# A change to a kernel

A Trainium2 kernel in Tile. Each change is traced through the code before it is run; then its result is given, and at the end why.

## The inputs

From the reference program:

~~~python
D_MODEL = 1024
BATCH = 1
SEQ = 256
DEPTH = 1
RET_HEADS = 4
RET_V_DIM = D_MODEL // 2 // RET_HEADS
RET_QK_DIM = RET_V_DIM // 2
RET_CHUNK = 128
ATT_HEAD_DIM = 64
ATT_HEADS = D_MODEL // 2 // ATT_HEAD_DIM
DILATED_CONFIGS = ((128, 1), (512, 4), (2048, 16))
N_EXPERTS = 16
EC_CAPACITY_FACTOR = 2
D_FF_EXPERT = 2048
RET_QK_W = RET_HEADS * RET_QK_DIM
RET_V_W = RET_HEADS * RET_V_DIM
ATT_W = ATT_HEADS * ATT_HEAD_DIM
MIX_WIDTH = RET_V_W + ATT_W
IN_PROJ_WIDTH = 2 * RET_QK_W + 2 * RET_V_W + 3 * ATT_W
RMS_EPS = 1e-6
GN_EPS = 1e-5
MASK_VALUE = -1e30
DEPTH_2 = 2
POOL_GROUPS = 4
POOL_GROUP_DIM = 128
POOL_WIDTH = POOL_GROUPS * POOL_GROUP_DIM
POOL_WINDOWS = (2, 4, 8, 16)
LRU_HEADS = 10
LRU_HEAD_DIM = 128
LRU_WIDTH = LRU_HEADS * LRU_HEAD_DIM
CONV_WIDTH = 4
LRU_C = 8.0
D_FF = 2816
EPS = 1e-6
IN_WIDTH = POOL_WIDTH + 2 * LRU_WIDTH + 2 * D_MODEL
_drawn_inputs = setup_inputs
def setup_inputs(seed=0):
    out = dict(first_inputs(seed))
    for name, value in second_inputs(seed + 1).items():
        if name != "x":
            out[name + "_2"] = value
    return out
def setup_inputs(seed=0):
    import zlib
    import numpy as np
    out = dict(_drawn_inputs(seed))
    spreads = {}
    factors = {'g_pre_mix': 3.035,
     'g_post_ffn': 8.0,
     'norm_ffn1_2': 5.054,
     'norm_mix_2': 3.944,
     'pool_b_2': 51.052,
     'conv_b_2': 3.479,
     'lru_b_a_2': 49.927,
     'lru_b_x_2': 38.147,
     'norm_ffn2_2': 5.966,
     'final_norm_2': 8.734}
    for name, (base, spread) in spreads.items():
        noise = np.random.default_rng([zlib.crc32(name.encode()), seed]).standard_normal(out[name].shape)
        drawn = base * np.exp(spread * noise) if base else spread * noise
        out[name] = __import__('jax').numpy.asarray(drawn.astype(out[name].dtype))
    for name, factor in factors.items():
        out[name] = (out[name] * factor).astype(out[name].dtype)
    return out
~~~

## The kernel

This version passes the check below. Parts that the changes do not touch are left out, as marked.

~~~python
import math
from contextlib import ExitStack
import concourse.bass as bass
import concourse.tile as tile
from concourse import mybir
from concourse.masks import make_identity
F32 = mybir.dt.float32
F32R = mybir.dt.float32r
I32 = mybir.dt.int32
AF = mybir.ActivationFunctionType
OP = mybir.AluOpType
AX = mybir.AxisListType
PSUM = bass.MemoryType.PSUM
P = 128
# ... lines 15 to 23 stand in the diff
    return slice(t * P, (t + 1) * P)
class K:
    def __init__(s, ctx, tc):
        s.ctx, s.tc, s.nc = ctx, tc, tc.nc
        s.cp = ctx.enter_context(tc.tile_pool(name="const", bufs=1))
        s.ring = ctx.enter_context(tc.tile_pool(name="ring", bufs=RA))
        s.ringb = None
        s.after = s.behind = s.front = s.pin = None
        s.nunit = s.npiece = 0
        s.ps = ctx.enter_context(tc.tile_pool(name="ps", bufs=2, space=PSUM))
        s.ident = s.cp.tile([P, P], F32, name="ident")
        make_identity(tc.nc, s.ident)
        s.mhalf = s.cp.tile([P, 1], F32, name="mhalf")
# ... lines 37 to 53 stand in the diff
        return t
    def split(s, src, eng=None):
        shape = list(src.shape)
        n = math.prod(shape[1:])
        t = s.wp.tile([P, 2, n], F32R, tag="w", name="hl")
        if len(shape) == 3:
            t = t.rearrange("p i (a b) -> p i a b", a=shape[1])
        a = s.nc.scalar.activation(t[:, 0], src, AF.Copy)
        b = (eng or s.nc.vector).tensor_tensor(t[:, 1], src, t[:, 0].bitcast(F32), OP.subtract)
        if s.after:
            for i, j in zip((a, b), s.after):
                s.queue(i, j)
        s.parts = (a, b)
        return t[:, 0], t[:, 1]
    def queue(s, ins, behind):
        s.tc.add_manual_dep(ins.ins, behind.ins.name, mybir.DependencyInfo(mybir.DependencyClass.NoSync, mybir.DependencyReason.DATA))
    def mm3(s, out, st, mv, start, stop):
# ... lines 71 to 102 stand in the diff
        nc.vector.tensor_scalar(q, y, v, y, OP.mult, OP.mult)
        nc.vector.tensor_scalar(q, q, -0.5, 1.5, OP.mult, OP.add)
        return y, q
    def log1p(s, p, e, z, z2, q):
        V = s.nc.vector
# ... lines 108 to 118 left out
    def load_rows(s, group, eng):
        rows = s.pd.tile([P, P], F32, tag="rows", name="rows", bufs=2)
        r = 0
        for _, v in group:
            yield rows, eng.dma_start(rows[r:r + v.shape[0], :], v)
            r += v.shape[0]
    def cols(s, group, rows, name):
        nc = s.nc
        res = {}
        n = sum(v.shape[0] for _, v in group)
        pt = s.bank("tr")
        nc.tensor.transpose(pt[:, :n], rows[:n, :], s.ident[:n, :n])
# ... lines 131 to 133 left out
        for k, v in group:
            res[k] = c[:, r:r + v.shape[0]]
            r += v.shape[0]
        return res
    def consts(s):
        nc = s.nc
        V = nc.vector
# ... lines 141 to 166 left out
    def mod_bank(s, I, i):
        pt = s.bank("up")
        for u in range(4):
            w = s.unit(I["w_ada"][0, u * 256:(u + 1) * 256, i * D:(i + 1) * D].rearrange("(a p) n -> p a n", p=P))
            for a in range(2):
                for n in range(2):
                    r = 32 * (2 * a + n)
                    s.nc.tensor.matmul(pt[r:r + 32, :], s.cb[:, 2 * u + a, :], w[:, a, half(n)], start=u == 0, stop=u == 3)
# ... lines 175 to 177 left out
    def mod_cols(s, I, i):
        V = s.nc.vector
        m = s.mod_bank(I, i)
        tp = s.bank("tr", (4, P))
        for j in range(4):
            s.nc.tensor.transpose(tp[:, j, :], m[:, tok(j)], s.ident)
        mc = s.sm.tile([P, 2, 4], F32, tag="mc", name="mc", bufs=4)
        v = tp.rearrange("p j (a n r) -> p a n j r", a=2, n=2)[:, :, :, :, 0]
# ... lines 186 to 188 left out
    def pieces(s, src):
        sh = list(src.shape)
        if len(sh) == 3:
            m = 512 // sh[2]
            vs = [src[:, i:i + m, :] for i in range(0, sh[1], m)]
        else:
            vs = [src[:, i:i + 512] for i in range(0, sh[1], 512)]
        res = []
        for v in vs:
            t = s.wp.tile([P, 2, 512], F32R, tag="w", name="hl")
            if len(sh) == 3:
                t = t.rearrange("p i (a b) -> p i a b", a=v.shape[1])
            s.nc.scalar.activation(t[:, 0], v, AF.Copy)
            s.npiece += 1
            eng = s.nc.gpsimd if s.npiece % PM == 0 else s.nc.vector
            eng.tensor_tensor(t[:, 1], v, t[:, 0].bitcast(F32), OP.subtract)
            res.append((t[:, 0], t[:, 1]))
        return res
    def mod_row(s, I, i, acc, eng):
        s.nc.gpsimd.memset(acc, 0.0)
        eng.dma_start(acc[0:1, :], I["b_ada"][0:1, i * D:(i + 1) * D])
    def mod_unit(s, I, i, u, acc, first):
        w = s.unit(I["w_ada"][0, u * 256:(u + 1) * 256, i * D:(i + 1) * D].rearrange("(a p) n -> p a n", p=P))
        for a in range(2):
            c = s.sc[:, 2 * u + a:2 * u + a + 1]
            if first and u + a == 0:
                s.nc.vector.tensor_scalar(acc, w[:, a, :], c, None, OP.mult)
            else:
                s.nc.vector.scalar_tensor_tensor(acc, w[:, a, :], c, acc, OP.mult, OP.add)
    def mod_sum_cols(s, i, acc):
        pt = s.bank("acc", (KT, 2))
        for k in range(KT):
            s.nc.tensor.matmul(pt[:, k, :], acc[:, tok(k)], s.one[:, :2], start=True, stop=True)
# ... lines 222 to 224 left out
    def mod_sum_rows(s, acc, out):
        for n in range(2):
            pt = s.bank("acc")
            s.nc.tensor.matmul(pt, s.one, acc[:, half(n)], start=True, stop=True)
            s.nc.vector.tensor_tensor(out[:, half(n)], pt, out[:, half(n)], OP.mult)
# ... lines 230 to 236 stand in the diff
        for n in range(2):
            nc.vector.tensor_scalar(xn[:, half(n)], x[:, t, half(n)], y, q, OP.mult, OP.mult)
        return xn
    def residual(s, t, x, src, g, y):
        nc = s.nc
        p = s.pa.tile([P, D], F32, tag="xn", name="p", bufs=2)
        for n in range(2):
            nc.vector.tensor_tensor(p[:, half(n)], src[n], g[:, half(n)], OP.mult)
# ... lines 245 to 254 stand in the diff
        return out
    def first(s, I, mid):
        nc, tc = s.nc, s.tc
        V, A, G, T = nc.vector, nc.scalar, nc.gpsimd, nc.tensor
        pa, pd, pe, sm = s.pa, s.pd, s.pe, s.sm
        x = s.cp.tile([P, 2, D], F32, name="x")
        rows = s.rows
        for t in range(2):
            nc.sync.dma_start(x[:, t, :], I["x"][0, tok(t), :])
        group = [(n, rows(I[n])) for n in ("c", "g_pre_mix", "g_pre_ffn", "b_ada")]
        c0 = s.cols(group, [r for r, _ in s.load_rows(group, A)][0], "cols0")
        s.bada = c0["b_ada"]
        lg = sm.tile([P, 8], F32, name="lg", bufs=1)
        for i, n in enumerate(("ret_decay_fwd", "ret_decay_bwd")):
# ... lines 269 to 277 left out
        xn = [s.norm_rows(t, x) for t in range(2)]
        xT = []
        for k in range(0, KT, 2):
            pt = s.bank("acc", (2, S))
            for j in range(2):
                for t in range(2):
                    T.transpose(pt[:, j, tok(t)], xn[t][:, tok(k + j)], s.ident)
            xT.append(pt)
# ... lines 286 to 291 left out
        for k in range(KT):
            src = xT[k // 2][:, k % 2, :]
            A.activation(h[0][:, k, :S], src, AF.Identity, scale=am[:, k:k + 1])
            V.scalar_tensor_tensor(h[1][:, k, :S], src, am[:, k:k + 1], h[0][:, k, :S].bitcast(F32), OP.mult, OP.subtract)
# ... lines 296 to 299 left out
        unit = lambda c: s.unit(wv[:, :, c * S:(c + 1) * S])
        def chan(u, j, n):
            pt = s.bank("up")[:, :n]
            for q, w in enumerate(s.pieces(u[:, :, tok(j)])):
                for k in range(4):
                    kk = 4 * q + k
                    s.mm3(pt, (w[0][:, k, :], w[1][:, k, :]), (h[0][:, kk, :n], h[1][:, kk, :n]), kk == 0, kk == KT - 1)
            return pt
        us = {c: unit(c) for c in (10, 11, 6, 8)}
        for q, c in enumerate((10, 11)):
            pt = s.bank("up", (2, S))
            ws = s.pieces(us[c])
            for t in range(2):
                for k in range(KT):
                    w = ws[k // 2]
                    s.mm3(pt[:, t, :], (h[0][:, k, tok(t)], h[1][:, k, tok(t)]), (w[0][:, k % 2, :], w[1][:, k % 2, :]), k == 0, k == KT - 1)
            A.activation(av[:, :, q * S:(q + 1) * S], pt, AF.Copy)
# ... lines 317 to 327 left out
        for hd in range(4):
# ... lines 329 to 336 left out
        def shift(c):
# ... lines 338 to 344 left out
            tp = s.bank("tr", (2, P))
# ... lines 346 to 382 left out
        def att_b(p):
            for i in range(2):
                w = att[p][i]
                tp = s.bank("tr", (2, S))
# ... lines 387 to 400 left out
        mv = sm.tile([P, 8, 2], F32, name="mv", bufs=1)
        prs = {}
        def ret_a(p):
# ... lines 404 to 408 left out
            for i in range(2):
                pr = prs[2 * p + i] = s.tmp()
                V.tensor_tensor(pr, dk[:, 2 * p + i, :], pts[i].rearrange("p s t -> p (s t)"), OP.mult)
        def ret_v(hd, v):
            tp = s.bank("tr", (2, P))
# ... lines 414 to 416 left out
        def ret_b(hd):
            py = s.bank("acc", (2, P))
            pr = prs[hd].rearrange("p (s t) -> p s t", s=2)
# ... lines 420 to 500 left out
        acc = s.accs()
        def mmo(k, ws, first, last, ts=(0, 1)):
# ... lines 503 to 513 left out
        pt = s.bank("up", (16,))
        wrs = sm.tile([P, 16], F32, name="wrs", bufs=1)
        V.tensor_reduce(wrs, wr.rearrange("p k e -> p e k"), AX.X, OP.add)
        T.matmul(pt, one, wrs, start=True, stop=True)
# ... lines 518 to 529 left out
        ws = [s.pieces(wu[1][:, k, :]) for k in range(2)]
# ... lines 531 to 566 left out
        xs = [pa.tile([P, D], F32, tag="xn", name="xs", bufs=2) for t in range(2)]
        for n in range(2):
            for t in range(2):
                o = half(n)
                s.queue(A.activation(xs[t][:, o], x[:, t, o], AF.Identity, scale=y2[t]), s.exp)
                A.activation(xh[:, t, o], xs[t][:, o], AF.Copy)
                G.tensor_tensor(xl[:, t, o], xs[t][:, o], xh[:, t, o].bitcast(F32), OP.subtract)
# ... lines 574 to 583 left out
        pt = s.bank("tr")
        for t in range(2):
            T.transpose(pt[:, t * ne:(t + 1) * ne], ce[:, t * P:(t + 1) * P], s.ident[:ne, :ne])
# ... lines 587 to 590 left out
        for e in (slice(0, 1), slice(1, ne)):
# ... lines 592 to 597 left out
        def gather(k, n, pt, dst):
            for t in range(2):
                sl = sall[:, t, :n].rearrange("p e c -> p (e c)")
                T.matmul(pt, xh[:, t, tok(k)], sl, start=t == 0, stop=False)
                T.matmul(pt, xl[:, t, tok(k)], sl, start=False, stop=t == 1)
            s.xev = V.tensor_scalar(dst, pt, af[:, k:k + 1], bf[:, k:k + 1], OP.mult, OP.add)
        def gather0(k):
            gather(k, 1, s.bank("tr")[:, :32], x0[:, k, :])
        def gathers(k):
            gather(k, ne, s.bank("acc"), xe[k // 2][:, k % 2, :])
        gf = t4("ya", (D,))
        def later():
            row = pa.tile([P, D], F32, tag="xn", name="row", bufs=2)
            s.queue(nc.sync.dma_start(row[0:1, :], I["b_ada"][0:1, 5 * D:]), s.udma)
            s.queue(nc.sync.dma_start(row[32:33, :], I["g_post_ffn"]), s.udma)
            yield [flat(n)[:, t, :].bitcast(F32) for t, n in enumerate(("hh", "hl"))]
            for n in range(2):
                pt = s.bank("tr")
                T.matmul(pt, one[32:33, :], row[32:33, half(n)], start=True, stop=True)
                V.tensor_copy(gf[:, half(n)], pt)
                pt = s.bank("tr")
                T.matmul(pt, one, accm[5][:, half(n)], start=True, stop=False)
                T.matmul(pt, one[0:1, :], row[0:1, half(n)], start=False, stop=True)
                V.tensor_tensor(gf[:, half(n)], pt, gf[:, half(n)], OP.mult)
            yield
        def extra(pool, tag, n, **kw):
            def load(v):
                m = 2048 // n
                us = []
                for q in range(n):
                    u = pool.tile([P, m], F32, tag=tag, name="wx", **kw)
                    s.udma = nc.sync.dma_start(u, v[:, q * m:(q + 1) * m])
                    us += [u[:, g * 512:(g + 1) * 512] for g in range(m // 512)]
                return us
            return load
        more = [extra(pe, "dk", 1), extra(pe, "yg", 1), extra(s.wp, "w", 2), extra(s.wp, "w", 2), extra(pa, "xn", 2, bufs=2)]
# ... lines 634 to 649 stand in the diff
        return x, end
    def experts(s, I, x0, xe, gts, gather0, gathers, later, mid, more):
        nc = s.nc
        V, A, T = nc.vector, nc.scalar, nc.tensor
        pa = s.pa
        NE = gts.shape[2]
        for e in range(NE):
            ec = slice(e * 32, e * 32 + 32)
            gu = [s.bank("acc") for _ in range(2)]
            for k in range(KT):
# ... lines 660 to 665 left out
                for i, w in enumerate(("w_gate_e", "w_up_e")):
                    n = 2 * k + i - RA - RB
                    v = I[w][0, e, tok(k), :]
                    if e == 0 and 0 <= n < len(more):
                        u = more[n](v)
                    else:
                        u = s.unit(v)
                        u = [u[:, g * 512:(g + 1) * 512] for g in range(4)]
                    for g in range(4):
                        T.matmul(gu[i][32 * g:32 * g + 32, :], xk, u[g], start=k == 0, stop=k == KT - 1)
# ... lines 676 to 679 left out
            if e == 1:
                steps = later()
                ye = next(steps)
            elif e == 2:
                next(steps)
            elif e:
# ... lines 686 to 690 left out
            pt = s.bank("tr", (4, P))
            for j in range(4):
                T.transpose(pt[:, j, :], h[:, tok(j)], s.ident)
            ht = s.tmp().rearrange("p (j c) -> p j c", j=4)
            A.activation(ht, pt, AF.Copy)
            if e == NE - 1:
                py = s.accs()
                for t in range(2):
                    for n in range(2):
                        T.matmul(py[t][n], s.ident, ye[t][:, half(n)], start=True, stop=False)
            pt = s.bank("tr")
            for t in range(2):
                gr = s.sm.tile([P, 4, 32], F32, tag="gr", name="gr", bufs=2)
                a = V.tensor_copy(gr, gts[:, t, e:e + 1, :].to_broadcast([P, 4, 32]))
                if e == 0:
                    s.queue(a, s.xev)
                T.transpose(pt[:, tok(t)], gr.rearrange("p a b -> p (a b)"), s.ident)
            gT = s.sm.tile([P, S], F32, tag="gT", name="gT", bufs=2)
# ... lines 709 to 730 stand in the diff
                    T.matmul(pt, gT[:, tok(t)], pr[:, half(n)], start=True, stop=True)
                    if e == 0:
# ... lines 733 to 745 stand in the diff
    def work(s, tag, shape=(S,), dt=F32):
        bufs = {"a": 10, "e": 10, "v": 4, "th": 2, "uc": 5, "gw": 4, "t": 1, "ug": 1}[tag]
        return s.mp.tile([P, *shape], dt, tag=tag, name=tag, bufs=bufs)
    def hilo(s, src):
        hi, lo = s.work("a", dt=F32R), s.work("e", dt=F32R)
        s.nc.scalar.activation(hi, src, AF.Copy)
        s.nc.vector.tensor_tensor(lo, src, hi.bitcast(F32), OP.subtract)
# ... lines 753 to 779 stand in the diff
        stage.load(h)
# ... lines 781 to 816 stand in the diff
        nc.gpsimd.iota(ri, pattern=[[1, 16]], base=1, channel_multiplier=0)
        s.rc = s.cp.tile([P, 16], F32, name="rc")
        nc.vector.tensor_copy(s.rc, ri)
        nc.vector.reciprocal(s.rc, s.rc)
    def lru_consts(s, lam):
        nc = s.nc
        n = lam.shape[1]
        a, e, z, z2, p, q = [s.sm.tile([P, n], F32, name=f"lc{i}", bufs=1) for i in range(6)]
        V = nc.vector
# ... lines 826 to 836 left out
class FFN:
    def __init__(self, s, x, g, wup, wdn, late=False):
        self.late = late
        self.s, self.x, self.g, self.wdn = s, x, g, wdn
        self.F = wdn.shape[0]
        self.NC = self.F // S
        self.wv = wup.rearrange("(k p) f -> p k f", p=P)
    def units(self, c):
# ... lines 845 to 851 stand in the diff
        self.g0 = [(s.work("a", dt=F32R), s.work("e", dt=F32R)) for j in range(2)]
    def split0(self, q, behind=(), eng=None):
        s = self.s
        self.w0[q // 2].append(s.split(self.us[q // 2][:, 4 * (q % 2):4 * (q % 2) + 4, :], eng))
        for i, j in zip(s.parts, behind):
# ... lines 857 to 869 stand in the diff
        for j in range(2):
            g = self.g0[j]
            nc.scalar.activation(g[0][:, tok(t)], pt[:, j, :], AF.Copy)
            nc.vector.tensor_tensor(g[1][:, tok(t)], pt[:, j, :], g[0][:, tok(t)].bitcast(F32), OP.subtract)
    def up(self, c):
        s, nc = self.s, self.s.nc
        us = self.units(c)
        res = []
        for j in range(2):
# ... lines 879 to 884 stand in the diff
            res.append(s.hilo(sg))
        return res
    def dunit(self, c):
        u = self.s.unit(self.wdn[c * S:(c + 1) * S, :].rearrange("(j p) n -> p j n", p=P))
        return [self.s.split(u[:, j, :]) for j in range(2)]
    def run(self):
        s = self.s
        NC = self.NC
        self.acc = s.accs()
        prev = self.g0
        for c in range(1, NC):
            s.after = self.after if c == 1 else None
            gs = self.up(c)
            if c < NC - 1:
                w = self.dunit(c - 1)
                for j in range(2):
# ... lines 901 to 916 stand in the diff
        self.wv = w_in.rearrange("(k p) f -> p k f", p=P)
    def in_unit(self, o):
        return self.s.unit(self.wv[:, :, o:o + S])
    def load(self, h):
        s, V = self.s, self.s.nc.vector
        self.h = h
        self.w0 = [self.gw(c) for c in range(2)]
        self.hb = s.sm.tile([P, 2, self.H], F32, tag="hb", name="hb", bufs=1)
        V.tensor_scalar(self.hb[:, 0, :], self.ba, 0.5, None, OP.mult)
        V.tensor_scalar(self.hb[:, 1, :], self.bx, 0.5, None, OP.mult)
        m = s.hp.tile([P, 2, D], F32, tag="m", name="m")
        self.m = [m[:, t, :] for t in range(2)]
    def gw(self, c):
        u = self.in_unit(self.NPO + 2 * self.NLR + c * S)
# ... lines 931 to 941 stand in the diff
        return pt
    def pool_tile(self, u, j, gi):
        s = self.s
        V, A, G = s.nc.vector, s.nc.scalar, s.nc.gpsimd
        W = 2 << gi
        pt = self.proj(u, j)
        up = s.work("uc", (16 + S,))
        G.memset(up[:, 0:16], 0.0)
        A.activation(up[:, 16:], pt, AF.Copy)
        cur = up
        for b in range(gi + 1):
            nx = s.work("uc", (16 + S,))
            sh = 1 << b
            lo = 2 * sh - 1
            G.tensor_tensor(nx[:, lo:], cur[:, lo:], cur[:, lo - sh:16 + S - sh], OP.add)
            cur = nx
        po = s.work("v")
        G.tensor_tensor(po[:, :W], cur[:, 16:16 + W], s.rc[:, :W], OP.mult)
        G.tensor_tensor(po[:, :W], po[:, :W], up[:, 16:16 + W], OP.subtract)
        V.scalar_tensor_tensor(po[:, W:], cur[:, 16 + W:], 1.0 / W, up[:, 16 + W:], OP.mult, OP.subtract)
        self.po[gi] = po
    def pool_out(self, gi):
        s = self.s
        V, po = s.nc.vector, self.po[gi]
        pg = s.bank("tr")[:, :S]
        s.nc.tensor.matmul(pg, self.pwt[:, gi, :], po, start=True, stop=True)
        V.tensor_scalar(po, pg, self.pool_b[:, gi:gi + 1], self.pool_sc[:, gi:gi + 1], OP.add, OP.mult)
        return s.hilo(po)
    def lru_tile(self, u, j, hd):
        s = self.s
        pt = self.proj(u, j)
        uc = self.uc[hd] = s.work("uc", (16 + S,))
        s.nc.gpsimd.memset(uc[:, 12:16], 0.0)
        s.nc.scalar.activation(uc[:, 16:], pt, AF.Copy)
    def conv(self, hd):
        s = self.s
        V, A = s.nc.vector, s.nc.scalar
        c = self.uc[hd]
        col = lambda ap: ap[:, hd:hd + 1]
        v = s.work("v")
# ... lines 982 to 985 left out
    def gates(self, hd):
        s = self.s
        V, A, v = s.nc.vector, s.nc.scalar, self.v[hd]
        col = lambda ap: ap[:, hd:hd + 1]
        pg = s.bank("tr", (2, S))
        th = s.work("th", (2, S))
        for i in range(2):
            s.nc.tensor.matmul(pg[:, i, :], self.gwt[hd][:, i, :], v, start=True, stop=True)
        for i in range(2):
            A.activation(th[:, i, :], pg[:, i, :], AF.Tanh, scale=0.5, bias=self.hb[:, i, hd:hd + 1])
        tt = self.tall[:, hd, :]
        A.activation(tt, th[:, 0, :], AF.Tanh, scale=col(self.l2), bias=col(self.l2))
        aa = s.work("a")
        A.activation(aa, th[:, 0, :], AF.Exp, scale=col(self.l4), bias=col(self.l4))
        V.scalar_tensor_tensor(aa, aa, 1.0, tt, OP.add, OP.mult)
        V.tensor_scalar(aa, aa, -1.0, 1.0, OP.mult, OP.add)
        e = s.work("e")
# ... lines 1003 to 1005 left out
    def side(self, x):
        self.credit += x
        while self.credit >= 0.5 and self.todo:
            f, hd = self.todo[0]
            if self.uc[hd] is None:
# ... lines 1011 to 1014 left out
    def glog(self, c):
        s = self.s
        w = self.gw(c)
        pt = s.bank("up", (2, S))
        for t in range(2):
            s.rowmm(pt[:, t, :], t, self.h, w)
        return pt
    def run(self):
        s, nc, H = self.s, self.s.nc, self.H
        V, A, G = nc.vector, nc.scalar, nc.gpsimd
        m = self.m
        self.uc, self.L = [None] * H, [None] * H
        self.v, self.po = [None] * H, [None] * 4
        self.todo, self.credit = [(self.conv, 0)], 0.0
        for hd in range(H):
            self.todo += ([(self.conv, hd + 1)] if hd + 1 < H else []) + [(self.gates, hd)]
        self.tall = s.work("t", (H, S))
        ug = s.work("ug", (H, S))
        self.gwt = []
        pw = []
        for c in range(2):
            s.after = self.after if c == 0 else None
            u = self.in_unit(c * S)
            if c == 0:
                self.pwt = s.work("th", (4, P))
                nc.sync.dma_start(self.pwt, self.pool_w.rearrange("g c d -> c g d"))
            for j in range(2):
                self.pool_tile(u, j, 2 * c + j)
                if c == 1:
                    pw.append(self.pool_out(j))
        s.after = None
# ... lines 1046 to 1058 stand in the diff
                A.activation(ug[:, 2 * c + j, :], self.proj(u, j), AF.Copy)
                self.side(RATE)
            if c == 0:
                acc = s.accs()
                for b in range(2):
                    u = s.unit(self.w_pup[b * S:(b + 1) * S, :].rearrange("(j p) n -> p j n", p=P))
                    for j in range(2):
                        gi = 2 * b + j
                        s.tokmm(acc, pw[gi], s.split(u[:, j, :]), gi == 0, gi == 3)
                for t in range(2):
                    V.scalar_tensor_tensor(m[t][:, half(0)], m[t][:, half(0)], 1.0, acc[t][0], OP.add, OP.mult)
        self.side(100)
        for c in (2, 3):
            pt = self.glog(c)
            for t in range(2):
# ... lines 1074 to 1080 stand in the diff
        for hd in range(H):
            tt, aa, e = self.L[hd]
            V.tensor_tensor(e, tt, e, OP.mult)
            V.tensor_tensor_scan(tt, aa, e, 0.0, OP.mult, OP.add)
            V.tensor_tensor(tt, ug[:, hd, :], tt, OP.mult)
            yl.append(s.hilo(tt))
# ... lines 1087 to 1095 stand in the diff
                A.activation(yall[:, t, 2 * n:2 * n + 2, :].rearrange("p c f -> p (c f)"), acc[t][n], AF.Copy)
        out = s.accs()
        def merge(c):
            pt = self.glog(4 + c)
# ... lines 1100 to 1128 stand in the diff
        return end, upd
def launch(tc, I, out):
    nc = tc.nc
    with ExitStack() as ctx:
        s = K(ctx, tc)
        def rows(ap):
            if len(ap.shape) == 3:
                ap = ap.rearrange("a b c -> a (b c)")
            if len(ap.shape) == 2:
# ... lines 1138 to 1140 left out
        with ExitStack() as c1:
            s.wp = c1.enter_context(tc.tile_pool(name="wpa", bufs=4))
            s.pe = c1.enter_context(tc.tile_pool(name="pe", bufs=1))
            s.pd = c1.enter_context(tc.tile_pool(name="pd", bufs=1))
            s.ringb = c1.enter_context(tc.tile_pool(name="ringb", bufs=RB))
            s.sm = c1.enter_context(tc.tile_pool(name="small1", bufs=4))
            s.pa = c1.enter_context(tc.tile_pool(name="pa", bufs=1))
            cols = {}
            def consts():
# ... lines 1150 to 1153 left out
                for g in groups:
                    for r, a in s.load_rows(g, nc.sync):
                        s.queue(a, s.udma)
                        yield
                    crow.append(r)
                yield
                for i, g in enumerate(groups):
# ... lines 1161 to 1165 left out
            x, end = s.first(I, mid)
            end(0)()
            add = end(1)
            s.ringb = None
# ... lines 1170 to 1174 left out
        for l in range(2):
            stages += [
                FFN(s, x, W("norm_ffn1", l), W("ffn1_w_up", l), W("ffn1_w_down", l), l == 0),
                Mixer(s, x, W("norm_mix", l), W("w_in", l), W("pool_w", l), C("pool_b", 4, l), C("pool_scale", 4, l),
                      W("w_pool_up", l), C("conv_w", 40, l).rearrange("p (k h) -> p k h", k=4), C("conv_b", 10, l),
                      W("lru_w_a", l), C("lru_b_a", 10, l), W("lru_w_x", l), C("lru_b_x", 10, l), l2[:, l * 10:(l + 1) * 10],
# ... lines 1181 to 1187 stand in the diff
        fn = s.work("ug", (D,))
        nc.sync.dma_start(fn, s.bcast(I["final_norm_2"], D))
        s.tail_out(x, end, upd, fn, out)
_INS = ["x", "c", "w_ada", "b_ada", "g_pre_mix", "g_post_mix", "g_pre_ffn", "g_post_ffn", "w_in", "ret_decay_fwd",
# ... lines 1192 to 1195 left out
def kernel(**inputs):
# ... lines 1197 to 1201 left out
    for name in _INS:
        a = np.ascontiguousarray(inputs[name])
        arrays[f"in_{name}_dram"] = a
        aps[name] = nc.dram_tensor(f"in_{name}_dram", a.shape, mybir.dt.from_np(a.dtype), kind="ExternalInput").ap()
    out = nc.dram_tensor("out_0_dram", (1, S, D), F32, kind="ExternalOutput").ap()
# ... lines 1207 to 1210 left out
~~~

## The check

Each version is built for the chip and then run in the instruction-level simulator with its race detector on. The run must end, and the outputs must be finite and agree with the reference within bounds. A version can fail by a data race, a semaphore race, a deadlock, NaN or inf, wrong values, a read of memory that it has not written, or a refusal by the build. The simulator fills memory that was never written with NaN and refuses most reads of bytes that still belong to an earlier tile. Tile gives a tile its slot at its first write; tiles of one tag take their slots in the order in which the code first writes them, while other ready work may be reordered; a deadlock over slots is found when the kernel is built.

## Change 1, to the kernel above

~~~diff
--- before.py
+++ after.py
@@ -15,9 +15,10 @@
 D = 1024
 KT = 8
 S = 256
-RA, RB = 6, 5
+RA, RB = 5, 6
 RATE = 0.5
 PM = 4
+EA, EB = 6, 7
 def half(n):
     return slice(n * 512, (n + 1) * 512)
 def tok(t):
@@ -37,17 +38,20 @@
         s.nc.vector.memset(s.mhalf, -0.5)
     def unit(s, view, t=None):
         r = s.ring
-        if s.ringb is not None and s.nunit % (RA + RB) % 2:
+        if s.ringb is not None and s.nunit % (RA + RB) % 2 == (RA > RB):
             r = s.ringb
         if t is None:
             s.nunit += 1
             t = r.tile([P, 2048], F32, tag="w", name="w")
-        if len(view.shape) == 3:
+        if len(view.shape) == 4:
+            t = t.rearrange("p (a b c) -> p a b c", a=view.shape[1], b=view.shape[2])
+        elif len(view.shape) == 3:
             a, b = view.shape[1:]
             t = t[:, : a * b].rearrange("p (a b) -> p a b", a=a)
         else:
             t = t[:, : view.shape[1]]
-        s.udma = s.nc.sync.dma_start(t, view)
+        for i in range(view.shape[1]) if len(view.shape) == 4 else (slice(None),):
+            s.udma = s.nc.sync.dma_start(t[:, i], view[:, i])
         if s.front:
             s.queue(s.udma, s.front)
             s.front = None
@@ -71,32 +75,42 @@
         mm = s.nc.tensor.matmul
         a = mm(out, st[0], mv[0], start=start, stop=False)
         mm(out, st[0], mv[1], start=False, stop=False)
-        mm(out, st[1], mv[0], start=False, stop=stop)
+        s.mm = mm(out, st[1], mv[0], start=False, stop=stop)
         if s.behind:
             s.queue(a, s.behind)
     def bank(s, tag, shape=(512,)):
         return s.ps.tile([P, *shape], F32, tag=tag, name=tag, bufs=4 if tag == "acc" else 2)
     def accs(s):
         return [[s.bank("acc") for n in range(2)] for t in range(2)]
-    def tokmm(s, acc, st, w, first, last, ts=(0, 1)):
-        for n in range(2):
+    def tokmm(s, acc, st, w, first, last, ts=(0, 1), ns=(0, 1)):
+        for n in ns:
             for t in ts:
                 s.mm3(acc[t][n], (st[0][:, tok(t)], st[1][:, tok(t)]), (w[0][:, half(n)], w[1][:, half(n)]), first, last)
+    def finish(s, acc, t, pairs, a, b):
+        ops = [(g[j], w[j]) for g, w in pairs for j in range(2)]
+        for i in range(a, b):
+            n, k = divmod((0, 1, 4, 2, 5, 3, 6, 7)[i], 4)
+            s.tokmm(acc, *ops[k], False, k == 3, (t,), (n,))
     def chanmm(s, out, w, h):
         for k in range(KT):
             s.mm3(out, (w[0][:, k, :], w[1][:, k, :]), (h[0][:, k, :], h[1][:, k, :]), k == 0, k == KT - 1)
     def rowmm(s, out, t, h, ws, k0=0, k1=KT):
+        mm = s.nc.tensor.matmul
         for k in range(k0, k1):
-            w = ws[k // 4]
-            s.mm3(out, (h[0][:, k, tok(t)], h[1][:, k, tok(t)]), (w[0][:, k % 4, :], w[1][:, k % 4, :]), k == 0, k == KT - 1)
+            for i in range(2):
+                a = mm(out, h[0][:, k, tok(t)], ws[k // 4][i][:, k % 4, :], start=k + i == 0, stop=False)
+                if s.behind:
+                    s.queue(a, s.behind)
+        for k in range(k0, k1):
+            s.mm = mm(out, h[1][:, k, tok(t)], ws[k // 4][0][:, k % 4, :], start=False, stop=k == KT - 1)
     def rstd(s, ss, n, eps, behind=None):
         nc = s.nc
         v = s.sm.tile([P, 1], F32, tag="v", name="v")
         a = nc.vector.tensor_scalar(v, ss[:, 0:1], 1.0 / n, eps, OP.mult, OP.add)
+        for i in range(1, ss.shape[1]):
+            a = nc.vector.scalar_tensor_tensor(v, ss[:, i:i + 1], 1.0 / n, v, OP.mult, OP.add)
         if behind:
             s.queue(a, behind)
-        for i in range(1, ss.shape[1]):
-            nc.vector.scalar_tensor_tensor(v, ss[:, i:i + 1], 1.0 / n, v, OP.mult, OP.add)
         y = s.sm.tile([P, 1], F32, tag="y", name="y")
         s.pow = nc.gpsimd.tensor_tensor(y, v, s.mhalf, OP.pow)
         q = s.sm.tile([P, 1], F32, tag="q", name="q")
@@ -230,7 +244,7 @@
     def norm_rows(s, t, x):
         nc = s.nc
         xn = s.pa.tile([P, D], F32, tag="xn", name="xn", bufs=2)
-        ss = s.sm.tile([P, 2], F32, tag="ss", name="ss")
+        ss = s.sm.tile([P, 3], F32, tag="ss", name="ss")
         for n in range(2):
             nc.scalar.activation(xn[:, half(n)], x[:, t, half(n)], AF.Square, accum_out=ss[:, n:n + 1])
         y, q = s.rstd(ss, D, 1e-6)
@@ -245,10 +259,10 @@
         for n in range(2):
             nc.vector.scalar_tensor_tensor(x[:, t, half(n)], p[:, half(n)], y, x[:, t, half(n)], OP.mult, OP.add)
     def rms(s, src, out=None, behind=None):
-        ss = s.sm.tile([P, 2], F32, tag="ss", name="ss")
+        ss = s.sm.tile([P, 3], F32, tag="ss", name="ss")[:, :len(src)]
         junk = s.tmp()
-        for n in range(2):
-            s.nc.scalar.activation(junk, src[n], AF.Square, accum_out=ss[:, n:n + 1])
+        for n, i in enumerate(src):
+            s.nc.scalar.activation(junk[:, :i.shape[1]], i, AF.Square, accum_out=ss[:, n:n + 1])
         y, q = s.rstd(ss, D, 1e-6, behind)
         out = y if out is None else out
         s.nc.vector.tensor_tensor(out, y, q, OP.mult)
@@ -634,16 +648,16 @@
         ye = s.experts(I, x0, xe, gts, gather0, gathers, later, mid, more)
         yx = s.cp.tile([P, 2], F32, name="yx")
         def end(t):
-            src = ye[t]
-            y = s.rms(src, yx[:, t:t + 1], s.pin)
-            for n in range(2):
-                a = V.tensor_tensor(src[n], src[n], gf[:, half(n)], OP.mult)
-                if s.pin:
+            src, bank = ye[t]
+            y = s.rms([i for i, _ in src], yx[:, t:t + 1], s.pin)
+            for n, (i, o) in enumerate(src):
+                a = V.tensor_tensor(i, i, gf[:, o], OP.mult)
+                if s.pin and n:
                     s.queue(a, s.pin)
             def add():
-                for n in range(2):
-                    o = x[:, t, half(n)]
-                    s.pin = V.scalar_tensor_tensor(o, src[n], y, o, OP.mult, OP.add)
+                for i in range(2):
+                    o = x[:, t, half(i)]
+                    s.pin = V.scalar_tensor_tensor(o, bank[i], y, o, OP.mult, OP.add)
                     if t:
                         s.queue(s.pin, s.xs)
             return add
@@ -709,22 +723,31 @@
             A.activation(gT, pt[:, :S], AF.Copy)
             dn = [s.bank("up") for _ in range(2)]
             wd = I["w_down_e"][0, e].rearrange("(g j p) n -> p j g n", g=4, p=P)
-            def down(n, j, u):
+            def down(n, j, u, c=slice(0, 512)):
                 for g in range(4):
-                    T.matmul(dn[n][32 * g:32 * g + 32, :], ht[:, j, 32 * g:32 * g + 32], u(g), start=j == 0, stop=j == 3)
+                    T.matmul(dn[n][32 * g:32 * g + 32, c], ht[:, j, 32 * g:32 * g + 32], u(g), start=j == 0, stop=j == 3)
             pr = pa.tile([P, D], F32, tag="xn", name="pr", bufs=2)
             if e < NE - 1:
                 for j in range(4):
                     us = [s.unit(wd[:, j, 2 * q:2 * q + 2, :]) for q in range(2)]
                     for n in range(2):
                         down(n, j, lambda g: us[g // 2][:, g % 2, half(n)])
+                A.activation(pr[:, half(0)], dn[0], AF.Copy)
+                V.tensor_copy(pr[:, half(1)], dn[1])
             else:
-                for n in range(2):
-                    for j in range(4):
-                        u = s.unit(wd[:, j, :, half(n)])
-                        down(n, j, lambda g: u[:, g, :])
-            A.activation(pr[:, half(0)], dn[0], AF.Copy)
-            V.tensor_copy(pr[:, half(1)], dn[1])
+                res = [([], py[t]) for t in range(2)]
+                for n, c in ((0, slice(0, 512)), (1, slice(0, 256)), (1, slice(256, 512))):
+                    w = c.stop - c.start
+                    o = slice(n * 512 + c.start, n * 512 + c.stop)
+                    m = 512 // w
+                    for j in range(0, 4, m):
+                        u = s.unit(wd[:, j:j + m, :, o])
+                        for i in range(m):
+                            down(n, j + i, lambda g: u[:, i, g, :], c)
+                    V.tensor_copy(pr[:, o], dn[n][:, c])
+                    for t in range(2):
+                        T.matmul(py[t][n][:, c], gT[:, tok(t)], pr[:, o], start=False, stop=True)
+                        res[t][0].append((py[t][n][:, c], o))
             def fin(t, e=e, gT=gT, pr=pr):
                 for n in range(2):
                     pt = s.bank("tr")
@@ -733,13 +756,10 @@
                         V.tensor_copy(ye[t][:, half(n)], pt)
                     else:
                         V.tensor_tensor(ye[t][:, half(n)], ye[t][:, half(n)], pt, OP.add)
-        for n in range(2):
-            for t in range(2):
-                T.matmul(py[t][n], gT[:, tok(t)], pr[:, half(n)], start=False, stop=True)
-        return py
+        return res
     def open2(s):
         ctx, tc = s.ctx, s.tc
-        s.wp = ctx.enter_context(tc.tile_pool(name="wp", bufs=8, reuse_waits="tile"))
+        s.wp = ctx.enter_context(tc.tile_pool(name="wp", bufs=9, reuse_waits="tile"))
         s.sm = ctx.enter_context(tc.tile_pool(name="small", bufs=3, reuse_waits="tile"))
         s.hp = ctx.enter_context(tc.tile_pool(name="hp", bufs=1, reuse_waits="tile"))
         s.mp = ctx.enter_context(tc.tile_pool(name="mp", bufs=1, reuse_waits="tile"))
@@ -753,27 +773,38 @@
         return hi, lo
     def new_h(s):
         return [s.hp.tile([P, KT, S], F32R, tag=n, name=n) for n in ("hTh", "hTl")]
-    def norm_t(s, t, x, upd, g, h):
+    def norm(s, t, x, upd, g, xn=None, both=False):
         nc = s.nc
-        xn = s.hp.tile([P, D], F32, tag="xn", name="xn", bufs=1)
+        if xn is None:
+            xn = s.hp.tile([P, D], F32, tag="xn", name="xn", bufs=1)
         ss = s.sm.tile([P, 2], F32, tag="ss", name="ss")
         for n in range(2):
+            o = half(n)
             upd(t, n)
-            s.sq = nc.scalar.activation(xn[:, half(n)], x[:, t, half(n)], AF.Square, accum_out=ss[:, n:n + 1])
-        y, q = s.rstd(ss, D, 1e-6)
+            s.sq = nc.scalar.activation(s.bank("tr") if both else xn[:, o], x[:, t, o], AF.Square, accum_out=ss[:, n:n + 1])
+            if both:
+                a = nc.vector.tensor_tensor(xn[:, o], x[:, t, o], g[:, o], OP.mult)
+        y, q = s.rstd(ss, D, 1e-6, a if both else None)
         nc.vector.tensor_tensor(y, y, q, OP.mult)
         for n in range(2):
-            s.xs = nc.vector.scalar_tensor_tensor(xn[:, half(n)], x[:, t, half(n)], y, g[:, half(n)], OP.mult, OP.mult)
-        for n in range(2):
-            pt = s.bank("tr", (4, P))
-            for j in range(4):
-                tr = nc.tensor.transpose(pt[:, j, :], xn[:, tok(n * 4 + j)], s.ident)
-            if n == 0:
-                tr0 = tr
-            hi, lo = [i[:, 4 * n:4 * n + 4, tok(t)] for i in h]
-            a = nc.scalar.activation(hi, pt, AF.Copy)
-            b = nc.vector.tensor_tensor(lo, pt, hi.bitcast(F32), OP.subtract)
-        return a, b, tr0
+            o = half(n)
+            if not both:
+                s.xs = nc.vector.scalar_tensor_tensor(xn[:, o], x[:, t, o], y, g[:, o], OP.mult, OP.mult)
+            elif n == 0:
+                s.xs = nc.vector.tensor_scalar(xn[:, o], xn[:, o], y, None, OP.mult)
+            else:
+                s.xa = nc.scalar.activation(xn[:, o], xn[:, o], AF.Copy, scale=y)
+        return xn
+    def cols_h(s, t, n, xn, h, behind=None):
+        nc = s.nc
+        pt = s.bank("tr", (4, P))
+        for j in range(4):
+            s.tr = nc.tensor.transpose(pt[:, j, :], xn[:, tok(n * 4 + j)], s.ident)
+            if behind:
+                s.queue(s.tr, behind)
+        hi, lo = [i[:, 4 * n:4 * n + 4, tok(t)] for i in h]
+        a = nc.scalar.activation(hi, pt, AF.Copy)
+        return a, nc.vector.tensor_tensor(lo, pt, hi.bitcast(F32), OP.subtract)
     def boundary(s, x, end, upd, stage):
         h = s.new_h()
         g = s.work("ug", (D,))
@@ -781,36 +812,46 @@
         s.front = s.nc.sync.dma_start(g, s.bcast(stage.g, D))
         s.queue(s.front, s.udma)
         end(0)
-        a, b, _ = s.norm_t(0, x, upd, g, h)
+        xn = s.norm(0, x, upd, g)
         if stage.late:
+            for n in range(2):
+                a, b = s.cols_h(0, n, xn, h)
             stage.split0(0, (s.sq, s.pow), s.nc.gpsimd)
             stage.split0(1, (s.sq, s.xs))
             stage.split0(2, (s.sq, s.pow), s.nc.gpsimd)
             s.xs = b
-        end(1)
-        if stage.late:
+            end(1)
             stage.split0(3, (a, s.pin))
+        else:
+            end(1, 0, EA)
+            s.cols_h(0, 0, xn, h, s.mm)
+            s.behind = s.tr
+            end(1, EA, EB)
+            s.cols_h(0, 1, xn, h, s.mm)
+            s.behind = s.tr
+            end(1, EB, 8)
+            s.behind = None
         pt = s.bank("up", (2, S))
         stage.head(0, pt, 0, 14)
-        *stage.after, tr = s.norm_t(1, x, upd, g, h)
-        s.behind = tr
-        stage.head(0, pt, 14, 16)
+        xn = s.norm(1, x, upd, g)
+        s.cols_h(1, 0, xn, h)
+        s.behind = s.tr
+        stage.head(0, pt, 14, 15)
+        stage.after = s.cols_h(1, 1, xn, h, s.mm)
+        s.behind = s.tr
+        stage.head(0, pt, 15, 16)
         s.behind = None
-        stage.head(1, s.bank("up", (2, S)), 0, 16)
+        pt = s.bank("up", (2, S))
+        stage.head(1, pt, 0, 8)
+        stage.turn(0)
+        stage.head(1, pt, 8, 16)
     def tail_out(s, x, end, upd, fn, out):
-        nc = s.nc
+        o = s.hp.tile([P, 2, D], F32, tag="m", name="o")
         for t in range(2):
             end(t)
-            xn = s.hp.tile([P, D], F32, tag="xn", name="xn", bufs=1)
-            ss = s.sm.tile([P, 2], F32, tag="ss", name="ss")
+            s.norm(t, x, upd, fn, o[:, t, :], True)
             for n in range(2):
-                upd(t, n)
-                nc.scalar.activation(xn[:, half(n)], x[:, t, half(n)], AF.Square, accum_out=ss[:, n:n + 1])
-            y, q = s.rstd(ss, D, 1e-6)
-            nc.vector.tensor_tensor(y, y, q, OP.mult)
-            for n in range(2):
-                nc.vector.scalar_tensor_tensor(xn[:, half(n)], x[:, t, half(n)], y, fn[:, half(n)], OP.mult, OP.mult)
-                (nc.sync if n else nc.scalar).dma_start(out[0, tok(t), half(n)], xn[:, half(n)])
+                (s.nc.sync, s.nc.scalar)[n].dma_start(out[0, tok(t), half(n)], o[:, t, half(n)])
     def pool_consts(s):
         nc = s.nc
         ri = s.cp.tile([P, 16], I32, name="ri")
@@ -845,7 +886,7 @@
         return [self.s.unit(self.wv[:, :, o + c * S:o + (c + 1) * S]) for o in (0, self.F)]
     def load(self, h):
         s = self.s
-        self.h = h
+        self.h, self.sg = h, {}
         self.us, self.w0 = self.units(0), [[], []]
         for q in range(0 if self.late else 4):
             self.split0(q)
@@ -857,13 +898,16 @@
             s.queue(i, j)
     def head(self, t, pt, k0, k1):
         s, nc = self.s, self.s.nc
-        for k in range(k0, k1):
-            s.rowmm(pt[:, k // KT, :], t, self.h, self.w0[k // KT], k % KT, k % KT + 1)
+        for k in range(k0, k1, 4):
+            s.rowmm(pt[:, k // KT, :], t, self.h, self.w0[k // KT], k % KT, min(k1 - k, 4) + k % KT)
         if k1 < 16:
             return
-        sg = s.work("v")
+        sg = self.sg[t] = s.work("v")
         nc.scalar.activation(sg, pt[:, 0, :], AF.Silu)
         nc.vector.tensor_tensor(sg, sg, pt[:, 1, :], OP.mult)
+    def turn(self, t):
+        s, nc = self.s, self.s.nc
+        sg = self.sg[t]
         pt = s.bank("tr", (2, P))
         for j in range(2):
             nc.tensor.transpose(pt[:, j, :], sg[:, tok(j)], s.ident)
@@ -879,6 +923,8 @@
             pt = s.bank("up", (2, S))
             for i in range(2):
                 s.chanmm(pt[:, i, :], s.split(us[i][:, :, tok(j)]), self.h)
+            if c == 1 and j == 0:
+                self.turn(1)
             sg = s.work("v")
             nc.scalar.activation(sg, pt[:, 0, :], AF.Silu)
             nc.vector.tensor_tensor(sg, sg, pt[:, 1, :], OP.mult)
@@ -901,16 +947,14 @@
                     s.tokmm(self.acc, prev[j], w[j], c == 1 and j == 0, False)
                 prev = gs
         last = [(prev, self.dunit(NC - 2)), (gs, self.dunit(NC - 1))]
-        def end(t):
-            for i, (g, w) in enumerate(last):
-                for j in range(2):
-                    s.tokmm(self.acc, g[j], w[j], False, i == 1 and j == 1, ts=(t,))
+        def end(t, a=0, b=8):
+            s.finish(self.acc, t, last, a, b)
         def upd(t, n):
             o = self.x[:, t, half(n)]
             s.nc.vector.scalar_tensor_tensor(o, self.acc[t][n], 0.5, o, OP.mult, OP.add)
         return end, upd
 class Mixer:
-    H, late = 10, None
+    H, late = 10, False
     NPO, NLR = 512, 1280
     def __init__(self, s, x, g, w_in, pool_w, pool_b, pool_sc, w_pup, cw, cb, wa, ba, wx, bx, l2, l4, w_lup, w_out):
         self.__dict__.update({k: v for k, v in locals().items() if k != "self"})
@@ -931,11 +975,13 @@
         return [self.s.split(u[:, 4 * i:4 * i + 4, :]) for i in range(2)]
     def head(self, t, pt, k0, k1):
         s = self.s
-        for k in range(k0, k1):
-            s.rowmm(pt[:, k // KT, :], t, self.h, self.w0[k // KT], k % KT, k % KT + 1)
+        for k in range(k0, k1, 4):
+            s.rowmm(pt[:, k // KT, :], t, self.h, self.w0[k // KT], k % KT, min(k1 - k, 4) + k % KT)
         if k1 < 16:
             return
         s.nc.scalar.activation(self.m[t][:, :2 * S].rearrange("p (c f) -> p c f", c=2), pt, AF.Tanh, scale=0.5)
+    def turn(self, t):
+        pass
     def proj(self, u, j):
         pt = self.s.bank("up")[:, :S]
         self.s.chanmm(pt, self.s.split(u[:, :, tok(j)]), self.h)
@@ -1046,13 +1092,13 @@
         for c in range(5):
             u = self.in_unit(self.NPO + c * S)
             for j in range(2):
-                if c == 0:
-                    pw.append(self.pool_out(2 + j))
                 g = s.work("gw", (2, P))
                 for i, w in enumerate((self.wa, self.wx)):
                     nc.sync.dma_start(g[:, i], w[2 * c + j])
                 self.gwt.append(g)
                 self.lru_tile(u, j, 2 * c + j)
+                if c == 0:
+                    pw.append(self.pool_out(2 + j))
                 self.side(RATE)
             u = self.in_unit(self.NPO + self.NLR + c * S)
             for j in range(2):
@@ -1074,7 +1120,8 @@
                 o = m[t][:, c * S:(c + 1) * S]
                 A.activation(o, pt[:, t, :], AF.Tanh, scale=0.5)
                 V.scalar_tensor_tensor(o, o, 1.0, acc[t][1][:, (c - 2) * S:(c - 1) * S], OP.add, OP.mult)
-        A.activation(self.tall, self.tall, AF.Sqrt, scale=0.25)
+        for h in (slice(0, 2), slice(2, H)):
+            A.activation(self.tall[:, h], self.tall[:, h], AF.Sqrt, scale=0.25)
         for i in range(2):
             A.activation(ug[:, 5 * i:5 * i + 5], ug[:, 5 * i:5 * i + 5], AF.Gelu_apprx_tanh)
         yl = []
@@ -1087,9 +1134,11 @@
         acc = s.accs()
         for c in range(5):
             u = s.unit(self.w_lup[c * S:(c + 1) * S, :].rearrange("(j p) n -> p j n", p=P))
-            for j in range(2):
-                hd = 2 * c + j
-                s.tokmm(acc, yl[hd], s.split(u[:, j, :]), hd == 0, hd == H - 1)
+            ws = [s.split(u[:, j, :]) for j in range(2)]
+            for n in range(2):
+                for j in range(2):
+                    hd = 2 * c + j
+                    s.tokmm(acc, yl[hd], ws[j], hd == 0, hd == H - 1, ns=(n,))
         yall = s.work("t", (2, 4, S))
         for n in range(2):
             for t in range(2):
@@ -1100,29 +1149,31 @@
             sg = s.work("th", (2, S))
             A.activation(sg, pt, AF.Tanh, scale=0.5)
             o = slice(c * S, (c + 1) * S)
-            tp = s.bank("tr", (2, S))
             for t in range(2):
                 V.scalar_tensor_tensor(sg[:, t, :], sg[:, t, :], 1.0, yall[:, t, c, :], OP.add, OP.mult)
                 V.tensor_tensor(m[t][:, o], sg[:, t, :], m[t][:, o], OP.add)
+        def turn(c):
+            tp = s.bank("tr", (2, S))
+            for t in range(2):
                 for j in range(2):
                     nc.tensor.transpose(tp[:, j, tok(t)], m[t][:, tok(2 * c + j)], s.ident)
             return [s.hilo(tp[:, j, :]) for j in range(2)]
         def wout(c):
             u = s.unit(self.w_out[c * S:(c + 1) * S, :].rearrange("(j p) n -> p j n", p=P))
             return [s.split(u[:, j, :]) for j in range(2)]
-        prev = merge(0)
-        for c in range(1, 3):
-            mt = merge(c)
-            w = wout(c - 1)
+        merge(0)
+        merge(1)
+        mt = [turn(0)]
+        for c in range(2, 4):
+            merge(c)
+            mt.append(turn(c - 1))
+            w = wout(c - 2)
             for j in range(2):
-                s.tokmm(out, prev[j], w[j], c == 1 and j == 0, False)
-            prev = mt
-        mt = merge(3)
-        last = [(prev, wout(2)), (mt, wout(3))]
-        def end(t):
-            for i, (g, w) in enumerate(last):
-                for j in range(2):
-                    s.tokmm(out, g[j], w[j], False, i == 1 and j == 1, ts=(t,))
+                s.tokmm(out, mt[c - 2][j], w[j], c == 2 and j == 0, False)
+        mt.append(turn(3))
+        last = [(mt[c], wout(c)) for c in (2, 3)]
+        def end(t, a=0, b=8):
+            s.finish(out, t, last, a, b)
         def upd(t, n):
             o = self.x[:, t, half(n)]
             V.scalar_tensor_tensor(o, out[t][n], 0.5, o, OP.mult, OP.add)
@@ -1181,7 +1232,7 @@
                       l4[:, l * 10:(l + 1) * 10], W("w_lru_up", l), W("w_out", l)),
                 FFN(s, x, W("norm_ffn2", l), W("ffn2_w_up", l), W("ffn2_w_down", l)),
             ]
-        end, upd = (lambda t: t and add()), (lambda t, n: None)
+        end, upd = (lambda t, a=0, b=8: t and add()), (lambda t, n: None)
         for st in stages:
             s.boundary(x, end, upd, st)
             end, upd = st.run()
~~~

### Trace

1. Hunks in order.
- `RA, RB = 5, 6`; `EA, EB`: one 8 KiB slot moves from pool `ring` to `ringb`.
- `unit`: parity test, 4-D views, one DMA per `i`.
- `mm3`, `tokmm`, `finish`, `rowmm`: matmul order in PSUM.
- `rstd`: `behind` now applies to the last op of the loop over `ss.shape[1]`.
- `norm_rows`: `ss` goes from `[P, 2]` to `[P, 3]`.
- `rms`: `ss` is `[P, 3]` sliced to `len(src)`; `junk` is sliced.
- `end` in `first`: `ye[t]` becomes a pair.
- `experts`: the last expert is done in column slices 512, 256, 256; the final matmuls move inside.
- `open2`: `wp` 8 to 9.
- `norm_t` splits into `norm` and `cols_h`; `boundary` and `tail_out` are rewritten, `o` under tag `m`.
- FFN `head`/`turn`; Mixer `late`, `head`, `turn`, `pool_out` order, split Sqrt, `merge`/`turn`, `end`.

2. Rings. Does the parity fit the new counts? `s.nunit % 11 % 2 == (RA > RB)` is `== False`, i.e. residue 0. Indices 0,2,4,6,8,10 take `ringb` (6 units), and 1,3,5,7,9 take `ring` (5). That matches RB = 6 and RA = 5. RA + RB stays 11, so `n = 2 * k + i - RA - RB` is unchanged. In the first phase space is 8192 bytes less and 8192 more per partition. In the second, `ring` loses 8192 and `wp` (`[P, 2, n]` with n = 1024) gains 8192. The totals balance.

3. `unit` with four dims. `wd[:, j:j + m, :, o]` is `[128, 1, 4, 512]` or `[128, 2, 4, 256]`, 2048 elements each, so the rearrange covers the tile exactly. The DMAs write `t[:, 0]` and, for m = 2, `t[:, 1]`. For a 3-D view, `t[:, slice(None)]` is the old transfer. All bytes read by `u[:, i, g, :]` are written.

4. `rowmm`. With k0 = 0, k1 = 4 the first matmul has `start=k + i == 0` true, k = 0, i = 1 has it false, and the `h[1]` terms come after. `head(0, pt, 0, 14)` gives ranges 0..4, 4..8, then 0..4, 4..6 of the second half; `14, 15` gives 6..7 and `15, 16` gives 7..8. Only k = 7 stops. The second half starts after the first half is complete, so clearing that bank's bits harms no open sum: the Trainium skill's PSUM page says `first_mm` clears bits, not data.

5. `norm_rows`, by hand, t = 0. The tile is `ss = s.sm.tile([P, 3], F32, tag="ss", name="ss")`. The writers are `for n in range(2): ... accum_out=ss[:, n:n + 1]`, which fill columns 0 and 1. The call is `y, q = s.rstd(ss, D, 1e-6)`, with no slice. In `rstd`, `v` is formed from `ss[:, 0:1]`, then `for i in range(1, ss.shape[1])` runs with `ss.shape[1] == 3`, so i = 1 and i = 2. The trip i = 2 executes `scalar_tensor_tensor(v, ss[:, 2:3], 1.0 / n, v, OP.mult, OP.add)`.

6. Does anything write column 2? The hunk prints the whole region between the tile and the `rstd` call, and no memset stands there. `rms` writes a third column only of its own tile and slices with `[:, :len(src)]`; `norm` allocates `[P, 2]`. Only `norm_rows` passes three columns with two written. Before the change the shape was 2 and the trip i = 2 did not exist. So `ss[:, 2:3]` is read with no writer.

7. When? `xn = [s.norm_rows(t, x) for t in range(2)]` stands near the start of `first`, unconditionally, before any expert. The slot of tag `ss` is either untouched SBUF, filled with NaN, or holds an earlier tile's bytes, which the simulator refuses. Either way the read is of memory this tile never wrote. If it passed as data, `v` would be NaN, and `y`, `q`, `xn`, `h` with it.

8. Last expert. `dn[1]` is started twice, for columns 0..255 and then 256..511. The second start clears bits of the bank in each quadrant, but the first slice's sums are already stopped and its data stays. `py[t][n]` was started over all 512 columns by the `s.ident` matmul, so `start=False` on each slice meets set bits. `V.tensor_copy(pr[:, o], dn[n][:, c])` and the next slice's TensorE writes to the same bank are ordered by Tile's same-bank tracking.

9. `end` of `first`. `src` holds three pairs of widths 512, 256, 256, so `rms` fills columns 0, 1 and 2 of its slice, and `rstd` reads exactly those. `bank[i]` in `add` is the full 512-column bank. This closes.

10. `finish`. The order (0,1,4,2,5,3,6,7) gives n0k0, n0k1, n1k0, n0k2, n1k1, n0k3, n1k2, n1k3. Each pair occurs once, and stop falls on k = 3 for each n. `boundary` cuts at 6 and 7 and then 8, which covers all.

11. Slots and `turn`. In the FFN, `turn(0)` follows `head(0)` complete, and `turn(1)` is traced in `up(1)` before its own `sg`; two kept tiles of tag `v` fit in 4. Mixer `mt` lists four turns of two `hilo` pairs, at most 8 of 10 slots in `a` and `e`, which leaves at least two for the next FFN's `g0`. In `tail_out`, `o` has the shape of the mixer's `m`, and the Square's junk goes to a full fp32 `tr` bank, which ScalarE may write.

12. Forecast. The first and certain fault is the read of `ss[:, 2:3]` in `norm_rows`, met at the start on every schedule. The cause is an unwritten read; NaN is its consequence, so E is the nearest alternative label. The trace found no fault in the other places.

Verdict before the run: it reads memory that it has not written, or goes out of bounds (chance of passing: 3 in 100).

### Result

The version read memory that it had not written, or went out of bounds.

~~~text
RuntimeError: Attempt to read data for sbuf tensor ss_113 (id: 17) accessed memory that's uninitialized
~~~

## Why change 1 failed

Another version passed the same check. Against the failing version:

~~~diff
--- before.py
+++ after.py
@@ -244,7 +244,7 @@
     def norm_rows(s, t, x):
         nc = s.nc
         xn = s.pa.tile([P, D], F32, tag="xn", name="xn", bufs=2)
-        ss = s.sm.tile([P, 3], F32, tag="ss", name="ss")
+        ss = s.sm.tile([P, 3], F32, tag="ss", name="ss")[:, :2]
         for n in range(2):
             nc.scalar.activation(xn[:, half(n)], x[:, t, half(n)], AF.Square, accum_out=ss[:, n:n + 1])
         y, q = s.rstd(ss, D, 1e-6)
@@ -709,9 +709,6 @@
             A.activation(ht, pt, AF.Copy)
             if e == NE - 1:
                 py = s.accs()
-                for t in range(2):
-                    for n in range(2):
-                        T.matmul(py[t][n], s.ident, ye[t][:, half(n)], start=True, stop=False)
             pt = s.bank("tr")
             for t in range(2):
                 gr = s.sm.tile([P, 4, 32], F32, tag="gr", name="gr", bufs=2)
@@ -740,6 +737,8 @@
                     w = c.stop - c.start
                     o = slice(n * 512 + c.start, n * 512 + c.stop)
                     m = 512 // w
+                    for t in range(2):
+                        T.matmul(py[t][n][:, c], s.ident, ye[t][:, o], start=True, stop=False)
                     for j in range(0, 4, m):
                         u = s.unit(wd[:, j:j + m, :, o])
                         for i in range(m):
~~~

The change widens the statistics tile in `norm_rows` to `ss = s.sm.tile([P, 3], F32, tag="ss", name="ss")`, but the loop `for n in range(2)` still writes only `accum_out=ss[:, n:n + 1]`, columns 0 and 1. The whole tile then goes to `s.rstd(ss, D, 1e-6)`. There `for i in range(1, ss.shape[1])` now runs for i = 1 and i = 2, and the second trip reads `ss[:, 2:3]`, which nothing has written. The message names the sbuf tensor `ss_113` as "uninitialized", which fits this read. It does not name the instruction, but the `rstd` trip is the only printed read of an `ss` column without a writer, and the version that drops this trip passes.

The rule comes from the code (the trip count follows the tile's width) and from the message (a read of unwritten bytes is refused). In the kernel before the change, `ss` in `norm_rows` was `[P, 2]`, so the loop ended at i = 1. The new `rms` is protected by its slice `[:, :len(src)]`.

The repair's `[:, :2]` gives `ss.shape[1]` the value 2, so the trip i = 2 is not built. This is a cure: the sum again has its two halves and nothing else. The other hunks of the repair move the `s.ident` matmuls into `py` to the column loop of the last expert; they touch no `ss` tile, so they do not bear on this message.

A chip would be harmed too (not run): the code adds whatever lies in column 2, scaled by 1/n, to the mean square that normalizes every row.

The trace in hindsight. The forecast was right. Steps 5 and 6 decided it: width 3, two columns written, loop trips 1 and 2. Step 7 left two possibilities open, an untouched slot or an earlier tile's bytes; the message's "uninitialized" settles the first. 

Step 5's trips and step 10's eight pairs recount correctly, as do step 2's six and five units. Step 6's "Only `norm_rows` passes three columns with two written" holds for the printed callers of `rstd`; any caller on left-out lines is unseen. The trace named no second fault. The run stopped at this read, so its closings in steps 8 to 10 are not tested by this result.

To carry over. When a change widens a shared helper's operand and the helper loops over `shape[1]`, check for each caller that every column of the view it passes has been written, or that the view is sliced to the columns written.
